# Final RMSNorm, second half of the tokens: column statistics, a row rebuilt on TensorE, and two output tiles moved to GpSimd

A Trainium2 kernel in raw Bass, reviewed for correctness before it was run.

## The reference

~~~python
import math
import jax, jax.numpy as jnp
from jax import lax
import numpy as np
D_MODEL = 1024
BATCH = 1
SEQ = 512
DEPTH = 2
N_A_LAYERS = DEPTH // 2
N_B_LAYERS = DEPTH - N_A_LAYERS
S5_GROUP = 16
S5_GROUPS = D_MODEL // S5_GROUP
S5_STATE = 64
DT_MIN = 1e-3
DT_MAX = 1e-1
LAMBDA_RE_MAX = -1e-4
HEAD_DIM = 64
N_Q_HEADS = D_MODEL // HEAD_DIM
N_KV_HEADS = 4
Q_PER_KV = N_Q_HEADS // N_KV_HEADS
WINDOW = 128
BLOCK = 128
D_FF = 4 * D_MODEL
NORM_EPS = 1e-5
kernel_name = "yoco_s5_swa_sink_hybrid"
def rmsnorm(x, g):
    x32 = x.astype(jnp.float32)
    y = x32 * lax.rsqrt(jnp.mean(x32 * x32, axis=-1, keepdims=True) + NORM_EPS)
    return (y * g.astype(jnp.float32)).astype(x.dtype)
def s5_mixer(u, a_re, a_im, log_dt, b_re, b_im, c_re, c_im, d_skip, w_glu, b_glu):
    bsz, seq, _ = u.shape
    f32 = jnp.float32
    u32 = u.astype(f32)
    ug = u32.reshape(bsz, seq, S5_GROUPS, S5_GROUP)
    lam = lax.complex(jnp.minimum(a_re.astype(f32), LAMBDA_RE_MAX), a_im.astype(f32))
    dt = jnp.exp(log_dt.astype(f32))[:, None]
    lam_bar = jnp.exp(lam * dt)
    b_c = lax.complex(b_re.astype(f32), b_im.astype(f32))
    b_bar = ((lam_bar - 1.0) / lam)[:, :, None] * b_c
    bu = lax.complex(jnp.einsum('blgc,gpc->blgp', ug, jnp.real(b_bar)),
                     jnp.einsum('blgc,gpc->blgp', ug, jnp.imag(b_bar)))
    a = jnp.broadcast_to(lam_bar[None, None], (1, seq, S5_GROUPS, S5_STATE))
    def combine(left, right):
        a_l, b_l = left
        a_r, b_r = right
        return a_r * a_l, a_r * b_l + b_r
    _, states = lax.associative_scan(combine, (a, bu), axis=1)
    y = (jnp.einsum('blgp,gcp->blgc', jnp.real(states), c_re.astype(f32))
         - jnp.einsum('blgp,gcp->blgc', jnp.imag(states), c_im.astype(f32)))
    y = y.reshape(bsz, seq, D_MODEL) + d_skip.astype(f32) * u32
    y = jax.nn.gelu(y).astype(u.dtype)
    z = y @ w_glu + b_glu
    val, gate = jnp.split(z, 2, axis=-1)
    return val * jax.nn.sigmoid(gate)
def shared_kv(h, g_kv, w_kv, b_kv):
    bsz, seq, _ = h.shape
    kv = rmsnorm(h, g_kv) @ w_kv + b_kv
    k, v = jnp.split(kv, 2, axis=-1)
    return (k.reshape(bsz, seq, N_KV_HEADS, HEAD_DIM),
            v.reshape(bsz, seq, N_KV_HEADS, HEAD_DIM))
def window_blocks(t, nb):
    bsz = t.shape[0]
    tb = t.reshape(bsz, nb, BLOCK, N_KV_HEADS, HEAD_DIM)
    prev = jnp.concatenate([jnp.zeros_like(tb[:, :1]), tb[:, :-1]], axis=1)
    return jnp.moveaxis(jnp.concatenate([prev, tb], axis=2), 1, 0)
def swa_sink_attention(hn, k, v, w_q, b_q, sinks, w_o, b_o):
    bsz, seq, _ = hn.shape
    nb = seq // BLOCK
    f32 = jnp.float32
    scale = 1.0 / math.sqrt(HEAD_DIM)
    q = (hn @ w_q + b_q).reshape(bsz, nb, BLOCK, N_KV_HEADS, Q_PER_KV, HEAD_DIM)
    q = jnp.moveaxis(q, 1, 0)
    kw = window_blocks(k, nb)
    vw = window_blocks(v, nb)
    qi = jnp.arange(BLOCK)[:, None]
    kj = jnp.arange(2 * BLOCK)[None, :]
    diff = qi + BLOCK - kj
    band = (diff >= 0) & (diff < WINDOW)
    sink = sinks.astype(f32).reshape(N_KV_HEADS, Q_PER_KV)[None, :, :, None]
    def block_fn(args):
        n, qb, kb, vb = args
        s = jnp.einsum('bqkgd,bskd->bkgqs', qb.astype(f32), kb.astype(f32)) * scale
        valid = band & ((n - 1) * BLOCK + kj >= 0)
        s = jnp.where(valid, s, -jnp.inf)
        m = jnp.maximum(jnp.max(s, axis=-1), sink)
        p = jnp.exp(s - m[..., None])
        denom = jnp.sum(p, axis=-1) + jnp.exp(sink - m)
        o = jnp.einsum('bkgqs,bskd->bqkgd', p / denom[..., None], vb.astype(f32))
        return o.astype(hn.dtype)
    o = lax.map(block_fn, (jnp.arange(nb), q, kw, vw))
    o = jnp.moveaxis(o, 0, 1).reshape(bsz, seq, N_Q_HEADS * HEAD_DIM)
    return o @ w_o + b_o
def sq_relu_mlp(h, w_in, w_out):
    return jnp.square(jax.nn.relu(h @ w_in)) @ w_out
def setup_inputs(seed: int = 0) -> dict:
    key = jax.random.key(seed)
    ks = jax.random.split(key, 26)
    f32 = jnp.float32
    nrm = lambda k, shape, s: jax.random.normal(k, shape, f32) * s
    G, P, GC, D = S5_GROUPS, S5_STATE, S5_GROUP, D_MODEL
    HQ = N_Q_HEADS * HEAD_DIM
    HKV = N_KV_HEADS * HEAD_DIM
    x = jax.random.normal(ks[0], (BATCH, SEQ, D), f32)
    norm_mix = 1.0 + nrm(ks[1], (DEPTH, D), 0.02)
    norm_mlp = 1.0 + nrm(ks[2], (DEPTH, D), 0.02)
    norm_kv = 1.0 + nrm(ks[3], (D,), 0.02)
    norm_final = 1.0 + nrm(ks[4], (D,), 0.02)
    s5_a_re = -0.5 + nrm(ks[5], (N_A_LAYERS, G, P), 0.01)
    s5_a_im = (jnp.pi * jnp.arange(P, dtype=f32))[None, None, :] + nrm(ks[6], (N_A_LAYERS, G, P), 0.01)
    s5_log_dt = jax.random.uniform(ks[7], (N_A_LAYERS, G), f32, math.log(DT_MIN), math.log(DT_MAX))
    s5_b_re = nrm(ks[8], (N_A_LAYERS, G, P, GC), (2.0 * GC) ** -0.5)
    s5_b_im = nrm(ks[9], (N_A_LAYERS, G, P, GC), (2.0 * GC) ** -0.5)
    s5_c_re = nrm(ks[10], (N_A_LAYERS, G, GC, P), P ** -0.5)
    s5_c_im = nrm(ks[11], (N_A_LAYERS, G, GC, P), P ** -0.5)
    s5_d = nrm(ks[12], (N_A_LAYERS, D), 1.0)
    s5_w_glu = nrm(ks[13], (N_A_LAYERS, D, 2 * D), D ** -0.5)
    s5_b_glu = nrm(ks[14], (N_A_LAYERS, 2 * D), 0.01)
    w_kv = nrm(ks[15], (D, 2 * HKV), D ** -0.5)
    b_kv = nrm(ks[16], (2 * HKV,), 0.01)
    w_q = nrm(ks[17], (N_B_LAYERS, D, HQ), D ** -0.5)
    b_q = nrm(ks[18], (N_B_LAYERS, HQ), 0.01)
    sinks = nrm(ks[19], (N_B_LAYERS, N_Q_HEADS), 0.5)
    w_o = nrm(ks[20], (N_B_LAYERS, HQ, D), HQ ** -0.5)
    b_o = nrm(ks[21], (N_B_LAYERS, D), 0.01)
    w_mlp_in = nrm(ks[22], (DEPTH, D, D_FF), D ** -0.5)
    w_mlp_out = nrm(ks[23], (DEPTH, D_FF, D), D_FF ** -0.5)
    return {"x": x, "norm_mix": norm_mix, "norm_mlp": norm_mlp, "norm_kv": norm_kv,
            "norm_final": norm_final, "s5_a_re": s5_a_re, "s5_a_im": s5_a_im,
            "s5_log_dt": s5_log_dt, "s5_b_re": s5_b_re, "s5_b_im": s5_b_im,
            "s5_c_re": s5_c_re, "s5_c_im": s5_c_im, "s5_d": s5_d, "s5_w_glu": s5_w_glu,
            "s5_b_glu": s5_b_glu, "w_kv": w_kv, "b_kv": b_kv, "w_q": w_q, "b_q": b_q,
            "sinks": sinks, "w_o": w_o, "b_o": b_o, "w_mlp_in": w_mlp_in,
            "w_mlp_out": w_mlp_out}
def reference(x, norm_mix, norm_mlp, norm_kv, norm_final, s5_a_re, s5_a_im, s5_log_dt,
              s5_b_re, s5_b_im, s5_c_re, s5_c_im, s5_d, s5_w_glu, s5_b_glu, w_kv, b_kv,
              w_q, b_q, sinks, w_o, b_o, w_mlp_in, w_mlp_out):
    h = x
    k = v = None
    for layer in range(DEPTH):
        if layer < N_A_LAYERS:
            hn = rmsnorm(h, norm_mix[layer])
            h = h + s5_mixer(hn, s5_a_re[layer], s5_a_im[layer], s5_log_dt[layer],
                             s5_b_re[layer], s5_b_im[layer], s5_c_re[layer], s5_c_im[layer],
                             s5_d[layer], s5_w_glu[layer], s5_b_glu[layer])
        else:
            if layer == N_A_LAYERS:
                k, v = shared_kv(h, norm_kv, w_kv, b_kv)
            bi = layer - N_A_LAYERS
            hn = rmsnorm(h, norm_mix[layer])
            h = h + swa_sink_attention(hn, k, v, w_q[bi], b_q[bi], sinks[bi], w_o[bi], b_o[bi])
        h = h + sq_relu_mlp(rmsnorm(h, norm_mlp[layer]), w_mlp_in[layer], w_mlp_out[layer])
    return rmsnorm(h, norm_final)
_drawn_inputs = setup_inputs
def setup_inputs(seed=0):
    import zlib
    import numpy as np
    out = dict(_drawn_inputs(seed))
    spreads = {}
    factors = {'norm_mix': 6.371,
     'norm_kv': 8.0,
     'norm_final': 8.074,
     's5_a_re': 64.0,
     's5_b_glu': 8.0,
     'b_kv': 46.775,
     'b_q': 8.0,
     'sinks': 64.0,
     'b_o': 46.278}
    for name, (base, spread) in spreads.items():
        noise = np.random.default_rng([zlib.crc32(name.encode()), seed]).standard_normal(out[name].shape)
        drawn = base * np.exp(spread * noise) if base else spread * noise
        out[name] = __import__('jax').numpy.asarray(drawn.astype(out[name].dtype))
    for name, factor in factors.items():
        out[name] = (out[name] * factor).astype(out[name].dtype)
    return out
~~~

## The kernel before

This version passed the check below.

Parts that the change does not touch are left out, as marked.

~~~python
from contextlib import ExitStack
import numpy as np
import concourse.bass as bass
from concourse import mybir
F32 = mybir.dt.float32
F32R = mybir.dt.float32r
ALU = mybir.AluOpType
ACT = mybir.ActivationFunctionType
AX = mybir.AxisListType
P = 128
D = 1024
L = 512
KT = D // P
FF = 4 * D
HALF = L // 2
HK = KT // 2
FB = FF // (HK * P)
PAIRS = 2 * (FB - 1)
N_OUT = FB - 2
EPS = 1e-5
J = 8
NK = L // J
C = 16
G = D // C
S = 64
GP = G // 2
OCT = 8
NO = G // OCT
OGP = OCT // 2
HD = 64
DEEP = 3
NQ = 16
NKV = 4
BLK = 128
NBLK = L // BLK
QUADS = 4
LAM_MAX = -1e-4
MLP_OUT, MLP_LAST = HK, HK + N_OUT * HK
MLP_UNITS = MLP_LAST + KT
U_GLU = 0
U_MLP = (U_GLU + 2 * KT, U_GLU + 2 * KT + MLP_UNITS + 4 + 2 * KT)
U_KV = U_MLP[0] + MLP_UNITS
U_Q = U_KV + 4
U_O = U_Q + KT
NU = U_MLP[1] + MLP_UNITS
assert U_O + KT == U_MLP[1] and U_GLU == 0 and NU % 4 == 0
OUT_TILES = N_OUT * KT
B_GLU = 0
B_MLP = (U_MLP[0], U_MLP[1] + OUT_TILES // 2)
B_KV, B_Q, B_O = (u + OUT_TILES // 2 for u in (U_KV, U_Q, U_O))
B_LAST = MLP_LAST + OUT_TILES // 2
OUT_SPLIT = MLP_OUT + 2
N_SPLIT = 2 * 2 * N_OUT
U_SIDE, N_SIDE = U_O + HK, 2 * HK
# ... lines 55 to 59 left out
RAW_OF = {A11: 1, A12: 2, S1: 3, A22: 4, S2: 5, S3: 0}
SUM_OF = {S1: 1, S2: 2, S3: 1, S4: 3}
FIRST, FOURTH, SECOND, THIRD, LAST = (A11, A12), (S1, A22), (S2,), (S3,), (S4,)
HEAD = (FIRST, SECOND, THIRD, FOURTH, LAST)
HEAD_S4 = 2
T1, T3, T2, T4 = range(4)
PRM = {}
# ... lines 67 to 70 left out
N_PRM = _at
NPOW = J + 1
CST = {}
# ... lines 74 to 77 left out
N_CST = _at
LAM = {}
_at = 0
for _name, _n in (("a_re", GP), ("a_im", GP), ("log_dt", GP), ("pow", NPOW), ("chunk", NK)):
    LAM[_name] = (_at, _at + _n)
    _at += _n
N_LAM = _at
COL = {}
_at = 0
for _name, _n in (("b_val", KT), ("b_gate", KT), ("g_mlp0", KT), ("g_kv", KT), ("g_q", KT), ("g_mlp1", KT),
                  ("g_out", KT), ("b_k", 2), ("b_q", KT), ("b_o", KT), ("b_v", NKV * HD), ("sink", NQ)):
    COL[_name] = (_at, _at + _n)
    _at += _n
N_COL = _at
H_MLP = (KT, KT + OUT_TILES + KT + KT)
SETUP_ARG, SETUP_EXP, SETUP_PH, SETUP_INV, SETUP_L, SETUP_X, SETUP_MS = 3, 2, 6, 9, 15, 28, 32
SETUP_LAG0, SETUP_R8, SETUP_TURN, SETUP_RSTD = 3, 6, 10, 11
T_DMA = 16 * J
WARM = (5, 1, 2)
H_FIRST = KT - 3
FIRST_ROUNDS = (NO - 4, NO - 3)
STAT_A = (1, 3, 4, 5)
TWO_PI = 6.283185
PI_ = 3.1415925
ROUND = 1.5 * 2.0 ** 23
def build(nc, panels, pairs, xu_d, x_d, lam_d, turns_d, prm_d, dd_d, cst_d, mask_d, col_d, out_d):
    ctx = ExitStack()
    with ctx:
        def sb(name, shape, dt=F32, where=ctx):
            return where.enter_context(nc.sbuf_tensor(name, shape, dt))
        def sem(name):
            return ctx.enter_context(nc.semaphore(name))
        ps = ctx.enter_context(nc.psum_tensor("ps", [P, 8, 512], F32))
        cst = sb("cst", [P, N_CST])
        sb("to_line_h", [P, 96])
        before = ExitStack()
        sb("h_first", [P, H_FIRST, L], where=before)
        w_2 = sb("w_2", [P, 2, OGP, J + 1, C], where=before)
        before.close()
# ... lines 117 to 124 left out
        k_im = sb("k_im", [P, 2, OGP, J, C], where=early)
        k_both = sb("k_both", [P, OGP, J, C], where=early)
        rs = sb("rs", [P, 2, OGP, NK], where=early)
        early.close()
        w_hi = sb("w_hi", [P, 4, D], F32R)
        w_lo = sb("w_lo", [P, 4, D], F32R)
        col = sb("col", [P, N_COL])
        acc = sb("acc", [P, L])
        rstd = sb("rstd", [P, L])
        rcol = sb("rcol", [P, NBLK])
        scol = sb("scol", [P, NBLK])
        t1 = sb("t1", [P, L])
        t2 = sb("t2", [P, 2, L])
        gate_sb = sb("gate_sb", [P, 2])
        eps = sb("eps", [P, 1])
        minus = sb("minus", [P, P], F32R)
        y_ps = ps.rearrange("p b n -> p (b n)")[:, 2 * L + 2 * P:3 * L + 2 * P]
        sq_sum = ps[:, 4, :]
        stats_of = (ps[:, 4, :], ps[:, 7, :], ps[:, 4, :])
        phases = (t1[:], t2[:, 0], t2[:, 1], acc[:])
        setup = ExitStack()
        small = sb("small", [P, 16, GP], where=setup)
        mag_arg = sb("mag_arg", [P, GP, NPOW], where=setup)
        ph_turn = sb("ph_turn", [P, GP, NPOW], where=setup)
        sin_l = sb("sin_l", [P, GP, NPOW], where=setup)
        cos_l = sb("cos_l", [P, GP, NPOW], where=setup)
        x_tmp = sb("x_tmp", [P, 2, GP, J], where=setup)
        x_im = sb("x_im", [P, GP, J], where=setup)
        squares = sb("squares", [P, 2, OCT * NK], where=setup)
        setup.close()
        s5 = ExitStack()
        sb("hid0_hi", [P, KT - 2, L], where=s5)
        k_even = sb("k_even", [C, 4, 2, P], where=s5)
        sb("hid0_lo", [P, KT - 2, L], where=s5)
        k_odd = sb("k_odd", [C, 4, 2, P], where=s5)
        lam = sb("lam", [P, N_LAM], where=s5)
        xy = sb("xy", [P, G, NK], where=s5)
# ... lines 162 to 231 left out
        t_mm, k_mm, b_mm, y_mm = sem("t_mm"), sem("k_mm"), sem("b_mm"), sem("y_mm")
        v_evac, k_evac = sem("v_evac"), sem("k_evac")
        rot, st_done = sem("rot"), sem("st_done")
        t_in = [sem("toep_in0"), sem("toep_in1")]
        gelu_done, y_turned, y_rest, negated = sem("gelu_done"), sem("y_turned"), sem("y_rest"), sem("negated")
        y_hi, y_lo = sem("y_hi"), sem("y_lo")
        sig_done, glu_val = sem("sig_done"), sem("glu_val")
        h_added, sq_tmp, sq_acc = sem("h_added"), sem("sq_tmp"), sem("sq_acc")
        n_hi, n_lo = sem("n_hi"), sem("n_lo")
        stat_mm, stat_v, stat_a = sem("stat_mm"), sem("stat_v"), sem("stat_a")
        stat_col_mm, stat_c, out_rstd = sem("stat_col_mm"), sem("stat_c"), sem("out_rstd")
        hid_t, hid_sq, hid_hi, hid_lo = sem("hid_t"), sem("hid_sq"), sem("hid_hi"), sem("hid_lo")
        kv_done = sem("kv_done")
        q_done, s_mm, s_masked, m_step = sem("q_done"), sem("s_mm"), sem("s_masked"), sem("m_step")
        p_exp, rden_done, p_norm = sem("p_exp"), sem("rden_done"), sem("p_norm")
        pt_mm, pt_v, pt_a = sem("pt_mm"), sem("pt_v"), sem("pt_a")
        o_mm, ot_hi, ot_lo = sem("o_mm"), sem("ot_hi"), sem("ot_lo")
        out_t, out_s = sem("out_tile"), sem("out_stored")
        def wait(eng, s, value):
            if not (isinstance(value, int) and value <= 0):
                eng.wait_ge(s, value)
        def C_(name):
            a, b = CST[name]
            return cst[:, a:b]
        def LM(name):
            a, b = LAM[name]
            return lam[:, a:b]
        def COLS(name):
            a, b = COL[name]
            return col[:, a:b]
        def PR(name):
            a, b = PRM[name]
            return prm[:, a:b]
        def octet(t, o):
            return t[:, o * OGP * C:(o + 1) * OGP * C].rearrange("p (g c) -> p g c", c=C)
        def pairs_of(o):
            return slice(o * OGP, (o + 1) * OGP)
# ... lines 269 to 301 left out
        def _(sp):
# ... lines 303 to 346 left out
                    load_pair(n0 + n)
                    load(base + 2 * n + 5, base + 2 * n + 6)
                load(base + 2 * PAIRS + 4, base + MLP_UNITS)
            load(4, 8)
            wait(sp, y_lo, KT)
            wait(sp, unit_done, U_GLU + 2)
            load_pair(0)
            load(8, U_MLP[0])
            load_mlp(0)
            load(U_KV, U_KV + 4)
            wait(sp, unit_done, U_KV + 1)
            sp.dma_start(mask[:], mask_d).then_inc(s_mask, 16)
            load(U_Q, U_Q + 4)
            load_pair(PAIRS)
            load(U_Q + 4, U_MLP[1])
            load_mlp(1)
            for c in range(2):
                cols = slice(c * L // 2, (c + 1) * L // 2)
                for m in range(0, KT, 2):
                    wait(sp, out_t, KT * c + m + 2)
                    sp.dma_start(out_d[m:m + 2, :, cols].rearrange("m p t -> p m t"), h[:, m:m + 2, cols]).then_inc(out_s, 16)
            sp.wait_ge(out_s, 16 * KT)
        @block.gpsimd
        def _(pool):
            mul, add, sub = ALU.mult, ALU.add, ALU.subtract
            tt = nc.gpsimd.tensor_tensor
            def gate():
                nc.gpsimd.tensor_tensor(gate_sb[:, 0:1], gate_sb[:, 1:2], gate_sb[:, 1:2], ALU.mult)
            nc.gpsimd.memset(gate_sb[:], 0.0)
            def weights_mul(o, parts=range(3)):
                wait(pool, w_done, 2 * o)
                factors = ((c_sum, l_re), (PR("c_re"), l_dif), (PR("c_im"), l_sum))
                for i in parts:
                    c, l = factors[i]
                    tt(w_mul[:, i, :, 1:], octet(c, o).unsqueeze(2).to_broadcast([P, OGP, J, C]),
                       l[:, pairs_of(o), 1:].unsqueeze(3).to_broadcast([P, OGP, J, C]), mul).then_inc(w_part, 1)
            def weights_sum(o):
                pool.wait_ge(w_part, 3 * o + 3)
                wait(pool, y_mm, o - 2)
                for ri, (a, b) in enumerate(((0, 2), (1, 0))):
                    tt(w_ri[o % 3][:, ri, :, 1:].rearrange("p g j c -> p g (j c)"),
                       w_mul[:, a, :, 1:].rearrange("p g j c -> p g (j c)"),
                       w_mul[:, b, :, 1:].rearrange("p g j c -> p g (j c)"), sub).then_inc(w_done, 1)
            def project_im(o):
                wait(pool, p_done, 2 * o - 2)
                tt(k_im[:, o % 2], octet(PR("b_re"), o).unsqueeze(2).to_broadcast([P, OGP, J, C]),
                   x_dif[:, pairs_of(o), :].unsqueeze(3).to_broadcast([P, OGP, J, C]), mul).then_inc(k_part, 1)
            def inputs(o):
                part = xy[:, o * OCT:(o + 1) * OCT, :]
                tt(part, part, rstd_u[:, 0].unsqueeze(1).to_broadcast([P, OCT, NK]), mul).then_inc(u_done, 1)
            nc.gpsimd.memset(p_0[:], 0.0).then_inc(zeroed, 1)
            nc.gpsimd.memset(st[:], 0.0).then_inc(zeroed, 1)
            wait(pool, s_lam, 16)
            nc.gpsimd.tensor_scalar(small[:, 1], LM("a_re"), LAM_MAX, 0.0, ALU.min, add).then_inc(clamped, 1)
            wait(pool, setup_v, SETUP_ARG)
            nc.gpsimd.memset(toep[:], 0.0).then_inc(zeroed, 1)
            nc.gpsimd.memset(decay[:, :, 0:1], 0.0).then_inc(zeroed, 1)
            wait(pool, setup_v, SETUP_INV)
            wait(pool, clamped, 1)
            tt(small[:, 5], small[:, 1], small[:, 8], mul).then_inc(scaled, 1)
            tt(small[:, 2], LM("a_im"), small[:, 8], mul).then_inc(scaled, 1)
            tt(small[:, 4], LM("a_im"), small[:, 8], mul).then_inc(scaled, 1)
            pool.wait_ge(scaled, 2)
            nc.gpsimd.tensor_scalar(small[:, 3], small[:, 2], -1.0, 0.0, mul, add).then_inc(scaled, 1)
            wait(pool, s_prm, 16)
            tt(PR("b_im"), PR("b_im"), PR("g"), mul).then_inc(setup_p, 1)
            tt(PR("b_re"), PR("b_re"), PR("g"), mul).then_inc(setup_p, 1)
            pool.wait_ge(setup_p, 2)
            tt(b_sum, PR("b_re"), PR("b_im"), add).then_inc(setup_p, 1)
            tt(c_sum[:], PR("c_re"), PR("c_im"), add).then_inc(setup_p, 1)
            wait(pool, setup_v, SETUP_L)
            pool.wait_ge(setup_p, 4)
            weights_mul(0, (0,))
            wait(pool, setup_v, SETUP_X)
            project_im(0)
            project_im(1)
            weights_mul(0, (1, 2))
            weights_sum(0)
            wait(pool, setup_a, SETUP_RSTD)
            inputs(0)
            wait(pool, s_dd, 16)
            tt(dd[:, 0], dd[:, 0], dd[:, 1], mul).then_inc(setup_p, 1)
            weights_mul(1)
            weights_sum(1)
            inputs(1)
            wait(pool, s_cst, 16)
            nc.gpsimd.tensor_scalar(minus[:], ident, -1.0, 0.0, mul, add).then_inc(negated, 1)
            project_im(2)
            weights_mul(2)
            weights_sum(2)
            inputs(2)
            for o in range(3, NO):
# ... lines 439 to 441 left out
                inputs(o)
            wait(pool, w_done, 2 * NO)
            def split(u):
                s = u % 4
                pool.wait_ge(raw_in[s % 2], 16 * (u // 2 + 1))
                wait(pool, unit_done, u - 3)
                if u >= len(FIRST_ROUNDS):
                    gate()
                    nc.gpsimd.tensor_scalar(w_hi[:, s, :], raw[:, s % 2, :], 1.0, 0.0, ALU.mult, ALU.add
                                            ).then_inc(w_hi_done, 1)
                pool.wait_ge(w_hi_done, nth_split(u) + 1)
                nc.gpsimd.tensor_tensor(w_lo[:, s, :], raw[:, s % 2, :], w_hi[:, s, :].bitcast(F32),
                                        ALU.subtract).then_inc(w_split, 1)
            split(0)
            split(1)
            wait(pool, p_done, 2 * NO)
            split(2)
            wait(pool, st_done, 2 * NO)
            for u in range(3, NU):
                if not by_vector(u):
                    split(u)
        @block.scalar
        def _(a):
            act_fn = nc.scalar.activation
            wait(a, s_lam, 16)
            act_fn(small[:, 0], LM("log_dt"), ACT.Exp).then_inc(setup_a, 1)
            wait(a, clamped, 1)
            act_fn(re2_ps, small[:, 1], ACT.Square).then_inc(setup_a, 1)
            act_fn(small[:, 7], LM("a_im"), ACT.Square).then_inc(setup_a, 1)
            wait(a, setup_v, SETUP_EXP)
            act_fn(tanh_ps[:, 1], tanh_ps[:, 0], ACT.Tanh, scale=0.5).then_inc(setup_a, 1)
            act_fn(mag_ps, mag_arg[:], ACT.Exp).then_inc(setup_a, 1)
            a.wait_ge(setup_a, 5)
            act_fn(r8[:], mag_ps[:, :, J:J + 1].rearrange("p g a -> p (g a)"), ACT.Copy).then_inc(setup_a, 1)
            wait(a, setup_v, SETUP_PH)
            act_fn(cos_l[:], ph_ps, ACT.Sin, scale=PI_).then_inc(setup_a, 1)
            act_fn(sin_l[:], ph_ps, ACT.Sin, scale=TWO_PI).then_inc(setup_a, 1)
            a.wait_ge(setup_a, 7)
            act_fn(sq_ps, cos_l[:], ACT.Square).then_inc(setup_a, 1)
            act_fn(turn8[:], ph_ps[:, :, J:J + 1].rearrange("p g a -> p (g a)"), ACT.Copy).then_inc(setup_a, 1)
            def lag0_weights(o):
                wait(a, y_mm, o - 2)
                for ri, c in enumerate(("c_re", "c_im")):
                    act_fn(w_ri[o % 3][:, ri, :, 0, :], octet(PR(c), o), ACT.Copy, scale=1.0 - 2.0 * ri).then_inc(w_lag0, 1)
            a.wait_ge(setup_a, SETUP_R8)
            act_fn(decay[:, :, 1:], r8[:].unsqueeze(2).to_broadcast([P, GP, NK - 1]), ACT.Copy).then_inc(decayed, 1)
            wait(a, turn_mm, 1)
            act_fn(turn_t[:], ps[0:8, 3, :], ACT.Copy).then_inc(turn_copied, 1)
            wait(a, s_prm, 16)
            for o in range(NO):
# ... lines 492 to 497 left out
            def frame(c):
                wait(a, frame_v, 2 * c + 2)
                pairs = slice(8 * c, 8 * c + 8)
                phase = phases[c].rearrange("p (g k) -> p g k", k=NK)
                act_fn(sink_[:, pairs], phase, ACT.Sin, scale=TWO_PI).then_inc(frame_a, 1)
                act_fn(cosk[:, pairs], phase, ACT.Sin, scale=PI_).then_inc(frame_a, 1)
                a.wait_ge(frame_a, 4 * c + 2)
                act_fn(cosk[:, pairs], cosk[:, pairs], ACT.Square).then_inc(frame_a, 1)
                a.wait_ge(frame_a, 4 * c + 3)
                act_fn(cosk[:, pairs], cosk[:, pairs], ACT.Copy, scale=-2.0, bias=1.0).then_inc(frame_a, 1)
            def copy_p(o):
                wait(a, p_done, 2 * o + 2)
                wait(a, zeroed, 3)
                wait(a, k_mm, o)
                for e in range(2):
                    r = slice(64 * e, 64 * e + 64)
                    act_fn(p_0[r, :, :, e, 0:C], p_ri[r, o % 2, :, :, 0, :], ACT.Copy).then_inc(p_copied, 1)
            def evacuate_v(o):
                wait(a, t_mm, o + 1)
                wait(a, b_mm, o - 1)
                act_fn(v_ri[:, o % 2].rearrange("p r g n -> p r (g n)"), ps[:, 0:2, :], ACT.Copy).then_inc(v_evac, 1)
            def evacuate_k(o):
                wait(a, k_mm, o + 1)
                wait(a, t_in[o % 2], T_DMA * (o // 2))
                for x in range(4):
                    act_fn(k_out[o % 2][:, x].rearrange("c g n -> c (g n)"), ps[32 * x:32 * x + C, 2, 0:2 * P],
                           ACT.Copy).then_inc(k_evac, 1)
            def gelu(o):
                wait(a, y_mm, o + 1)
# ... lines 527 to 529 left out
            def y_to_hi(o):
                wait(a, y_turned, o + 1)
                act_fn(hid[:, 0, 0, o, :], ps[:, 7, :], ACT.Copy).then_inc(y_hi, 1)
            def y_to_lo(o):
                wait(a, y_rest, o + 1)
                if o == NO - 2:
                    wait(a, t_in[1], T_DMA * NO // 2)
                act_fn(hid[:, 0, 1, o, :], ps[:, 7, :], ACT.Copy).then_inc(y_lo, 1)
            copy_p(0)
            wait(a, setup_v, SETUP_MS)
            act_fn(rstd_u[:, 0], rstd_u[:, 1], ACT.Sqrt).then_inc(setup_a, 1)
            evacuate_v(0)
            frame(0)
# ... lines 543 to 546 left out
            for o in range(NO):
# ... lines 548 to 564 left out
                if o in FIRST_ROUNDS:
                    u = FIRST_ROUNDS.index(o)
                    wait(a, raw_in[u], 16)
                    act_fn(w_hi[:, u, :], raw[:, u, :], ACT.Copy).then_inc(w_hi_done, 1)
            gelu(NO - 1)
            y_to_lo(NO - 2)
# ... lines 571 to 605 left out
            def root(n):
                wait(a, stat_v, 2 * n + 2)
                act_fn(rstd[:], stats_of[n], ACT.Sqrt).then_inc(stat_a, 1)
            wait(a, s_h, 32)
            wait(a, s_col, 16)
            for m in range(KT):
# ... lines 612 to 614 left out
                act_fn(t2[:, m % 2, :], ps[:, 2 * (m % 2) + 1, :], ACT.Sigmoid,
                       bias=COLS("b_gate")[:, m:m + 1]).then_inc(sig_done, 1)
                a.wait_ge(h_added, m + 1)
                norm_hi(0, m, [("g_mlp0", act)])
# ... lines 619 to 622 left out
            def mlp(layer):
# ... lines 624 to 626 left out
                for m in range(HK):
# ... lines 628 to 630 left out
                    a.wait_ge(first_sq, HK * layer + m + 1)
                    act_fn(hid[:, 0, 0, m, :], low, ACT.Copy).then_inc(hid_hi, 1)
                def square(p, i, tile, at):
                    a.wait_ge(relu_done, 2 * p + i + 1)
                    act_fn(tile, tile, ACT.Square).then_inc(squared, 1)
                    a.wait_ge(squared, 2 * p + i + 1)
                    act_fn(hid[:, 0, 0, at, :], tile, ACT.Copy).then_inc(hid_hi, 1)
                def o_round(pp, q, j):
                    a.wait_ge(raw_in[j], 16 * (base // 2 + OUT_SPLIT // 2 + pp + 1))
                    a.wait_ge(unit_done, base + OUT_SPLIT + 2 * pp + j - 3)
                    act_fn(w_hi[:, (2 * (q + 1) + j) % 4, :], raw[:, j, :], ACT.Copy).then_inc(o_hi_done, 1)
                def step(pp, q, beside=True, following=True):
                    p = n0 + pp
                    at = HK * ((q // 2 + 1) % 2) + 2 * (q % 2)
                    a.wait_ge(prod_done, 7 * p + 1)
                    a.wait_ge(joined, 4 + 4 * p)
                    act_fn(acc[:], x1, ACT.Copy).then_inc(u1_done, 1)
                    if following:
                        s_round(p + 1, FIRST, 7 * p + 2)
# ... lines 650 to 656 left out
                    a.wait_ge(hid_lo, FB * HK * layer + HK + 2 * pp - 1)
                    act_fn(sum_n2, wz[:, :, main], ACT.Copy).then_inc(wz_copied, 1)
                    a.wait_ge(prod_done, 7 * p + 5)
                    a.wait_ge(joined, 4 + 4 * p + 1)
                    act_fn(acc[:], x1, ACT.Copy).then_inc(u2_done, 1)
                    if following:
                        s_round(p + 1, SECOND, 7 * p + 5)
# ... lines 664 to 677 left out
                for m in range(KT // 2 if layer else KT):
                    a.wait_ge(bank_free, 4 + U0 + m + 1)
                    norm_hi(2 * layer + 1, m, [] if layer else [("g_kv", act), ("g_q", hid[:, 1])])
                if layer:
                    for c in range(2):
                        for m in range(KT // 2, KT):
                            half_square(U0, c, m)
                            if c == 1 and m == KT // 2:
                                deviation(0)
                    deviation(1)
            def half_square(U0, c, m):
                cols = slice(c * L // 2, (c + 1) * L // 2)
                a.wait_ge(bank_free, 4 + U0 + KT // 2 * c + m + 1)
                a.wait_ge(sq_acc, 3 * (KT - 1) + (3 * c if m > KT // 2 + 1 else 0) + m - 2)
                act_fn(t2[:, m % 2, cols], h[:, m, cols], ACT.Square).then_inc(sq_tmp, 1)
            def deviation(c):
                cols = slice(c * L // 2, (c + 1) * L // 2)
                a.wait_ge(stat_mm, 4 + c)
                act_fn(rstd[:, cols], ps[:, 7, cols], ACT.Sqrt, scale=1.0 / D, bias=eps[:, 0:1]).then_inc(stat_a, 1)
            mlp(0)
            root(1)
            wait(a, stat_c, 2)
            act_fn(rcol[:], scol[:], ACT.Sqrt).then_inc(stat_a, 1)
            def exps(Q):
                u, n, r = Q // NBLK, Q % NBLK, Q % DEEP
                a.wait_ge(m_step, 2 * Q + 2)
                at = slice(window(n).start, 2 * BLK + 1)
                for j in range(4):
                    act_fn(s_sb[:, r, j, at], s_sb[:, r, j, at], ACT.Exp, bias=negm[:, r, j:j + 1],
                           accum_out=den[:, r, j:j + 1]).then_inc(p_exp, 1)
            def norm_p(Q):
                u, n, r = Q // NBLK, Q % NBLK, Q % DEEP
                a.wait_ge(rden_done, Q + 1)
                for j in range(4):
                    act_fn(s_sb[:, r, j, window(n)], s_sb[:, r, j, window(n)], ACT.Copy,
                           scale=rden[:, r, j:j + 1]).then_inc(p_norm, 1)
            def turned(Q):
                u, n, q = Q // NBLK, Q % NBLK, Q % 2
                a.wait_ge(pt_mm, Q + 1)
                act_fn(pT[:, q, 0:2].rearrange("p t b n -> p t (b n)")[:, :, window(n)],
                       ps[:, 4, :].rearrange("p (t m) -> p t m", t=2)[:, :, window(n)], ACT.Copy).then_inc(pt_a, 1)
            def o_hi(Q):
                u, n, q = Q // NBLK, Q % NBLK, Q % 2
                a.wait_ge(o_mm, Q + 1)
                act_fn(hid[:, 0, 0, 2 * u:2 * u + 2, bass.ds(n * BLK, BLK)],
                       ps[:, 6 + q, 0:256].rearrange("p (t n) -> p t n", t=2),
                       ACT.Copy).then_inc(ot_hi, 1)
            def next_pair(Q):
                for blocks in {QUADS * NBLK: HEAD[:1], QUADS * NBLK + 1: HEAD[1:4], QUADS * NBLK + 2: HEAD[4:]}.get(Q, ()):
                    head_round(PAIRS, blocks)
            skewed([(norm_p, 1), (o_hi, 3), (turned, 2), (exps, 0), (next_pair, None)])
            for m in range(KT):
                u = U_SIDE + m
                a.wait_ge(raw_in[u % 2], 16 * (u // 2 + 1))
                a.wait_ge(unit_done, u - 3)
                act_fn(w_hi[:, u % 4, :], raw[:, u % 2, :], ACT.Copy).then_inc(o_hi_done, 1)
                a.wait_ge(bank_free, 4 + B_O + m + 1)
                norm_hi(2, m, [("g_mlp1", act)])
# ... lines 736 to 739 left out
        def _(v):
# ... lines 741 to 753 left out
            def over_j(t):
                return t.unsqueeze(2).to_broadcast([P, GP, J])
            nc.vector.memset(eps[:], EPS).then_inc(bank_free, 4)
            nc.vector.memset(rcol[:], 0.0).then_inc(joined, 4)
            nc.vector.memset(scol[:], 0.0).then_inc(o_split, 2)
            wait(v, s_lam, 16)
            im, dt = LM("a_im"), in_sb(0)
# ... lines 761 to 792 left out
            link(ts(numer[:, 1::2], twice(lim_ps[:, :, 1:2].rearrange("p g a -> p (g a)")), 1.0, None, mul))
            wait(v, scaled, 4)
            link(tt(by_re, numer[:, 0:3], in_sb(5).unsqueeze(1).to_broadcast([P, 3, GP]), mul))
            link(tt(by_im, numer[:, 1:4], small[:, 2:5], mul))
# ... lines 797 to 976 left out
            def mlp(layer):
# ... lines 978 to 1151 left out
                                square_sum(1, m - 1)
                            low_half(KT + 2 * m + 1, "g_kv", act, m)
                    if layer == 0:
                        square_sum(1, KT - 1)
                        for m in range(2):
                            low_half(KT + 2 * m + 2, "g_q", hid[:, 1], m)
                def half_output(c, m):
                    cols = slice(c * L // 2, (c + 1) * L // 2)
                    v.wait_ge(unit_done, U0 + KT // 2 * c + m + 1)
                    tt(h[:, m, cols], ps[:, (m + shift) % 4, cols], h[:, m, cols], ALU.add).then_inc(bank_free, 1)
                    if m < KT - 1:
                        at = 3 * (KT - 1) + 3 * c + m
                        v.wait_ge(sq_tmp, 3 * KT + KT // 2 * c + m + 1)
                        v.wait_ge(sq_acc, at - 1)
                        tt((acc if m == KT - 2 else sq_sum)[:, cols], sq_sum[:, cols], t2[:, m % 2, cols], ALU.add
                           ).then_inc(sq_acc, 1)
                def scaled(c, tiles):
                    cols = slice(c * L // 2, (c + 1) * L // 2)
                    if tiles[0] == 0:
                        wait(v, stat_a, STAT_A[3] + c)
                        nc.vector.reciprocal(rstd[:, cols], rstd[:, cols]).then_inc(out_rstd, 1)
                        v.wait_ge(out_rstd, c + 1)
                    for m in tiles:
                        stt(h[:, m, cols], h[:, m, cols], COLS("g_out")[:, m:m + 1], rstd[:, cols], ALU.mult, ALU.mult
                            ).then_inc(out_t, 1)
                last_output()
                if layer:
                    v.wait_ge(h_added, n0 + OUT_TILES + KT // 2)
                    for m in range(KT // 2, KT):
                        half_output(0, m)
                    half_output(1, 4)
                    scaled(0, range(0, 4))
                    half_output(1, 5)
                    scaled(0, range(4, KT))
                    half_output(1, 6)
                    half_output(1, 7)
                    scaled(1, range(KT))
            mlp(0)
            inverse(1, cols=True)
            for m in range(2, KT):
                low_half(KT + 2 * m + 2, "g_q", hid[:, 1], m)
            wait(v, stat_a, STAT_A[1])
            for t in range(2):
                wait(v, unit_done, U_KV + t + 1)
                wait(v, kv_done, t)
                tt(t1[:], ps[:, t, :], rstd[:], ALU.mult).then_inc(bank_free, 1)
                wait(v, bank_free, 4 + B_KV + t + 1)
                ts(kT[:, t, :], t1[:], COLS("b_k")[:, t:t + 1], None, ALU.add).then_inc(kv_done, 1)
            wait(v, unit_done, U_KV + 4)
            for n in range(NBLK):
                stt(v_sb[:, n, :], ps[:, 2 + n // 2, (n % 2) * 2 * P:(n % 2 + 1) * 2 * P], rcol[:, n:n + 1],
                    COLS("b_v"), ALU.mult, ALU.add).then_inc(kv_done, 1)
            v.wait_ge(kv_done, 2 + NBLK)
            v.sem_inc(bank_free, 2)
            wait(v, kv_done, 2 + NBLK)
            def queries(m):
                v.wait_ge(unit_done, U_Q + 1 + m)
                tt(t1[:], ps[:, query_bank(m), :], rstd[:], ALU.mult).then_inc(bank_free, 1)
                v.wait_ge(bank_free, 4 + B_Q + 1 + m)
                ts(qT[:, m, :], t1[:], COLS("b_q")[:, m:m + 1], HD ** -0.5, ALU.add, ALU.mult).then_inc(q_done, 1)
                v.wait_ge(q_done, m + 1)
            queries(0)
            queries(1)
            wait(v, s_mask, 16)
            def sinks(Q):
                u, n, r = Q // NBLK, Q % NBLK, Q % DEEP
                sink = COLS("sink")[:, 4 * u:4 * u + 4]
                ts(s_sb[:, r, :, 2 * BLK:], sink.unsqueeze(2), 1.0, None, ALU.mult).then_inc(m_step, 1)
            def maxima(Q):
                u, n, r = Q // NBLK, Q % NBLK, Q % DEEP
# ... lines 1222 to 1230 left out
            def denominators(Q):
                u, n, r = Q // NBLK, Q % NBLK, Q % DEEP
                v.wait_ge(p_exp, 4 * Q + 4)
                nc.vector.reciprocal(rden[:, r], den[:, r]).then_inc(rden_done, 1)
            def turned(Q):
                u, n, q = Q // NBLK, Q % NBLK, Q % 2
                v.wait_ge(pt_mm, Q + 1)
                ts(pT[:, q, 2:4].rearrange("p t b n -> p t (b n)")[:, :, window(n)],
                   ps[:, 5, :].rearrange("p (t m) -> p t m", t=2)[:, :, window(n)], 1.0, None, ALU.mult).then_inc(pt_v, 1)
            def o_low(Q):
                u, n, q = Q // NBLK, Q % NBLK, Q % 2
# ... lines 1242 to 1280 left out
        def _(pe):
# ... lines 1282 to 1465 left out
            def mlp(layer):
# ... lines 1467 to 1500 left out
                U0, B0 = base + MLP_LAST, vb + B_LAST
                def last_near(s, tiles=range(HK)):
                    unit(U0 + s, s, hid[:, 0], None, tiles, bank=(s + shift) % 4, free=(bank_free, B0 + s + 1))
                def step(pp, q, gaps):
# ... lines 1505 to 1532 left out
                def outs(pp, q):
                    return [lambda j=j: out_tile(pp, q, j) for j in range(4)]
                wait(pe, stat_a, STAT_A[2 * layer])
                pe.wait_ge(t_lo, 2 * HK * (layer + 1))
                pe.wait_ge(s_split, 7 * p0 + 7)
# ... lines 1538 to 1552 left out
            def final(U0, B0, x, shift):
                for c in range(2):
                    cols = slice(c * L // 2, (c + 1) * L // 2)
                    for s in range(4):
                        U = U0 + 4 + s
                        pe.wait_ge(*split_of(U))
                        pe.wait_ge(bank_free, B0 + 4 + s + 1 + 4 * c)
                        to = ps[:, (s + shift) % 4, cols]
                        for k in range(KT):
                            w = slice(k * P, (k + 1) * P)
                            mm(to, w_hi[:, s, w], x[:, 0, k, cols], start=(k == 0), stop=False)
                            mm(to, w_hi[:, s, w], x[:, 1, k, cols], start=False, stop=False)
                            last = mm(to, w_lo[:, s, w], x[:, 0, k, cols], start=False, stop=(k == KT - 1))
                        last.then_inc(unit_done, 1)
                        if c == 1 and s == 0:
                            half_stats(0)
                half_stats(1)
            def half_stats(c):
                cols = slice(c * L // 2, (c + 1) * L // 2)
                wait(pe, sq_acc, 3 * (KT - 1) + 3 * c + KT - 2)
                wait(pe, stat_a, STAT_A[3] - 1 + c)
                mm(ps[:, 7, cols], ones, acc[:, cols], start=True, stop=False)
                wait(pe, sq_tmp, 4 * KT + KT // 2 * c)
                mm(ps[:, 7, cols], ones, t2[:, (KT - 1) % 2, cols], start=False, stop=True).then_inc(stat_mm, 1)
            paired(U_GLU, 0, hid[:, 0], (y_lo, 1), range(6, KT - 1))
            rest_y(NO - 1)
            paired(U_GLU, 0, hid[:, 0], (y_lo, 1), range(KT - 1, KT))
            paired(U_GLU + 2, 2, hid[:, 0], (y_lo, 1))
            units(2 * KT - 4, U_GLU + 4, hid[:, 0], 0, B_GLU + 4)
            mlp(0)
            for t in range(2):
                unit(U_KV + t, t, act, (n_lo, KT + 1, 1), free=(bank_free, B_KV + t + 1))
                if t == 0:
                    stats(1)
                    column_stats()
            pe.wait_ge(*split_of(U_KV + 3))
            wait(pe, bank_free, B_KV + 4)
            for n in range(NBLK):
                tok = slice(n * P, (n + 1) * P)
                out = ps[:, 2 + n // 2, (n % 2) * 2 * P:(n % 2 + 1) * 2 * P].rearrange("p (a m) -> p a m", a=2)
                for k in range(KT):
                    w = slice(k * P, (k + 1) * P)
# ... lines 1595 to 1597 left out
            last.then_inc(unit_done, 2)
            def query_unit(m, tiles):
                free = 4 + B_KV + m + 1 if m < 2 else 4 + B_KV + 4 if m < 4 else 4 + B_Q + m - 1
                unit(U_Q + m, m % 4, hid[:, 1], (n_lo, 2 * KT + 1, 1), tiles, bank=query_bank(m), free=(bank_free, free))
            def out_unit(m, tiles):
                free = ((bank_free, B_O + m + 3), (bank_free, B_O + m + 3), (s_masked, QUADS * NBLK),
                        (s_masked, QUADS * NBLK))[m]
                wait(pe, ot_lo, NBLK * (tiles[-1] // 2 + 1))
                unit(U_O + m, m, hid[:, 0], None, tiles, bank=(m + 2) % 4, free=free)
            first_half, second_half = range(0, KT // 2), range(KT // 2, KT)
# ... lines 1608 to 1678 left out
def kernel(**inputs):
# ... lines 1680 to 1752 left out
    aps = [nc.dram_tensor(k, v.shape, F32, kind="ExternalInput").ap() for k, v in arrays.items()]
    out = nc.dram_tensor("out", (KT, P, L), F32, kind="ExternalOutput").ap()
# ... lines 1755 to 1758 left out
~~~

## The change

The change shortens the tail of the kernel. For the last 256 tokens the sums of squares are taken with tokens on partitions, so the square root and reciprocal act on two columns instead of a 256-wide row. TensorE then spreads the two columns back over all partitions by multiplying an all-ones matrix with a scaled identity, and VectorE scales tiles 2 to 7 straight from that PSUM row. ScalarE copies the row to `rstd` so that GpSimd, which cannot read PSUM, can finish tiles 0 and 1, which it has already multiplied by `g_out`.

~~~diff
--- before.py
+++ after.py
@@ -94,8 +94,9 @@
 SETUP_LAG0, SETUP_R8, SETUP_TURN, SETUP_RSTD = 3, 6, 10, 11
 T_DMA = 16 * J
 WARM = (5, 1, 2)
 H_FIRST = KT - 3
+BY_POOL = 2
 FIRST_ROUNDS = (NO - 4, NO - 3)
 STAT_A = (1, 3, 4, 5)
 TWO_PI = 6.283185
 PI_ = 3.1415925
@@ -139,8 +140,9 @@
         eps = sb("eps", [P, 1])
         minus = sb("minus", [P, P], F32R)
         y_ps = ps.rearrange("p b n -> p (b n)")[:, 2 * L + 2 * P:3 * L + 2 * P]
         sq_sum = ps[:, 4, :]
+        out_row = ps[:, 6, 0:HALF]
         stats_of = (ps[:, 4, :], ps[:, 7, :], ps[:, 4, :])
         phases = (t1[:], t2[:, 0], t2[:, 1], acc[:])
         setup = ExitStack()
         small = sb("small", [P, 16, GP], where=setup)
@@ -246,8 +248,10 @@
         p_exp, rden_done, p_norm = sem("p_exp"), sem("rden_done"), sem("p_norm")
         pt_mm, pt_v, pt_a = sem("pt_mm"), sem("pt_v"), sem("pt_a")
         o_mm, ot_hi, ot_lo = sem("o_mm"), sem("ot_hi"), sem("ot_lo")
         out_t, out_s = sem("out_tile"), sem("out_stored")
+        on_diagonal, row_done, row_copied = sem("on_diagonal"), sem("row_done"), sem("row_copied")
+        out_g, out_p = sem("out_scaled"), sem("out_by_pool")
         def wait(eng, s, value):
             if not (isinstance(value, int) and value <= 0):
                 eng.wait_ge(s, value)
         def C_(name):
@@ -361,10 +365,13 @@
             load(U_Q + 4, U_MLP[1])
             load_mlp(1)
             for c in range(2):
                 cols = slice(c * L // 2, (c + 1) * L // 2)
-                for m in range(0, KT, 2):
-                    wait(sp, out_t, KT * c + m + 2)
+                for m in (2, 4, 0, 6) if c else (0, 2, 4, 6):
+                    if c and m < BY_POOL:
+                        wait(sp, out_p, 1)
+                    else:
+                        wait(sp, out_t, KT * c + m + 2 - (BY_POOL if c else 0))
                     sp.dma_start(out_d[m:m + 2, :, cols].rearrange("m p t -> p m t"), h[:, m:m + 2, cols]).then_inc(out_s, 16)
             sp.wait_ge(out_s, 16 * KT)
         @block.gpsimd
         def _(pool):
@@ -459,8 +466,15 @@
             wait(pool, st_done, 2 * NO)
             for u in range(3, NU):
                 if not by_vector(u):
                     split(u)
+            own = h[:, 0:BY_POOL, HALF:]
+            pool.wait_ge(sq_tmp, 3 * KT + BY_POOL)
+            for m in range(BY_POOL):
+                nc.gpsimd.tensor_scalar(own[:, m], own[:, m], COLS("g_out")[:, m:m + 1], 0.0, mul, add).then_inc(out_g, 1)
+            pool.wait_ge(out_g, BY_POOL)
+            pool.wait_ge(row_copied, 1)
+            tt(own, own, rstd[:, HALF:].unsqueeze(1).to_broadcast([P, BY_POOL, HALF]), mul).then_inc(out_p, 1)
         @block.scalar
         def _(a):
             act_fn = nc.scalar.activation
             wait(a, s_lam, 16)
@@ -692,9 +706,14 @@
                 act_fn(t2[:, m % 2, cols], h[:, m, cols], ACT.Square).then_inc(sq_tmp, 1)
             def deviation(c):
                 cols = slice(c * L // 2, (c + 1) * L // 2)
                 a.wait_ge(stat_mm, 4 + c)
-                act_fn(rstd[:, cols], ps[:, 7, cols], ACT.Sqrt, scale=1.0 / D, bias=eps[:, 0:1]).then_inc(stat_a, 1)
+                if c == 0:
+                    act_fn(rstd[:, cols], ps[:, 7, cols], ACT.Sqrt, scale=1.0 / D, bias=eps[:, 0:1]).then_inc(stat_a, 1)
+                    return
+                act_fn(scol[:, 0:2], ps[:, 7, 0:2], ACT.Sqrt, scale=1.0 / D, bias=eps[:, 0:1]).then_inc(stat_a, 1)
+                a.wait_ge(row_done, 1)
+                act_fn(rstd[:, cols], out_row, ACT.Copy).then_inc(row_copied, 1)
             mlp(0)
             root(1)
             wait(a, stat_c, 2)
             act_fn(rcol[:], scol[:], ACT.Sqrt).then_inc(stat_a, 1)
@@ -1166,14 +1185,22 @@
                         tt((acc if m == KT - 2 else sq_sum)[:, cols], sq_sum[:, cols], t2[:, m % 2, cols], ALU.add
                            ).then_inc(sq_acc, 1)
                 def scaled(c, tiles):
                     cols = slice(c * L // 2, (c + 1) * L // 2)
-                    if tiles[0] == 0:
-                        wait(v, stat_a, STAT_A[3] + c)
+                    if c == 0 and tiles[0] == 0:
+                        wait(v, stat_a, STAT_A[3])
                         nc.vector.reciprocal(rstd[:, cols], rstd[:, cols]).then_inc(out_rstd, 1)
-                        v.wait_ge(out_rstd, c + 1)
+                        v.wait_ge(out_rstd, 1)
+                    elif c == 1:
+                        wait(v, stat_a, STAT_A[3] + 1)
+                        nc.vector.reciprocal(rcol[:, 0:2], scol[:, 0:2]).then_inc(out_rstd, 1)
+                        v.wait_ge(out_rstd, 2)
+                        tt(t1[:, 0:HALF].rearrange("p (n k) -> p n k", n=2), ident.unsqueeze(1).to_broadcast([P, 2, P]),
+                           rcol[:, 0:2].unsqueeze(2).to_broadcast([P, 2, P]), mul).then_inc(on_diagonal, 1)
+                        v.wait_ge(row_done, 1)
+                    row = out_row if c else rstd[:, cols]
                     for m in tiles:
-                        stt(h[:, m, cols], h[:, m, cols], COLS("g_out")[:, m:m + 1], rstd[:, cols], ALU.mult, ALU.mult
+                        stt(h[:, m, cols], h[:, m, cols], COLS("g_out")[:, m:m + 1], row, ALU.mult, ALU.mult
                             ).then_inc(out_t, 1)
                 last_output()
                 if layer:
                     v.wait_ge(h_added, n0 + OUT_TILES + KT // 2)
@@ -1184,9 +1211,9 @@
                     half_output(1, 5)
                     scaled(0, range(4, KT))
                     half_output(1, 6)
                     half_output(1, 7)
-                    scaled(1, range(KT))
+                    scaled(1, range(BY_POOL, KT))
             mlp(0)
             inverse(1, cols=True)
             for m in range(2, KT):
                 low_half(KT + 2 * m + 2, "g_q", hid[:, 1], m)
@@ -1570,11 +1597,23 @@
             def half_stats(c):
                 cols = slice(c * L // 2, (c + 1) * L // 2)
                 wait(pe, sq_acc, 3 * (KT - 1) + 3 * c + KT - 2)
                 wait(pe, stat_a, STAT_A[3] - 1 + c)
-                mm(ps[:, 7, cols], ones, acc[:, cols], start=True, stop=False)
-                wait(pe, sq_tmp, 4 * KT + KT // 2 * c)
-                mm(ps[:, 7, cols], ones, t2[:, (KT - 1) % 2, cols], start=False, stop=True).then_inc(stat_mm, 1)
+                if c == 0:
+                    mm(ps[:, 7, cols], ones, acc[:, cols], start=True, stop=False)
+                    wait(pe, sq_tmp, 4 * KT)
+                    mm(ps[:, 7, cols], ones, t2[:, (KT - 1) % 2, cols], start=False, stop=True).then_inc(stat_mm, 1)
+                    return
+                tokens = [slice(HALF + n * P, HALF + (n + 1) * P) for n in range(2)]
+                for n in range(2):
+                    mm(ps[:, 7, n:n + 1], acc[:, tokens[n]], ones[:, 0:1], start=(n == 0), stop=False, skip_group_check=True)
+                wait(pe, sq_tmp, 4 * KT + KT // 2)
+                for n in range(2):
+                    last = mm(ps[:, 7, n:n + 1], t2[:, (KT - 1) % 2, tokens[n]], ones[:, 0:1], start=False, stop=(n == 1),
+                              skip_group_check=True)
+                last.then_inc(stat_mm, 1)
+                wait(pe, on_diagonal, 1)
+                mm(out_row, ones, t1[:, 0:HALF], start=True, stop=True).then_inc(row_done, 1)
             paired(U_GLU, 0, hid[:, 0], (y_lo, 1), range(6, KT - 1))
             rest_y(NO - 1)
             paired(U_GLU, 0, hid[:, 0], (y_lo, 1), range(KT - 1, KT))
             paired(U_GLU + 2, 2, hid[:, 0], (y_lo, 1))
~~~

## The check

The check is the build for the chip, then a run in the instruction-level simulator with its race detector on. The run must end, and the outputs must be finite and agree with the reference within bounds. The ways it can end:

A. it passes
B. a data race: two accesses to the same memory (SBUF, PSUM or DRAM) that nothing orders, a PSUM bank conflict among them
C. a semaphore race: a wait that different increments can meet, or an increment or clear that is not ordered with a wait and can change what the wait sees
D. deadlock or hang: instructions wait on each other for ever, whether the build finds the cycle, the simulator stops, or the run times out
E. NaN or inf turns up in an output or on the way
F. wrong values: finite, but they differ from the reference by more than the check allows
G. a read of memory that was never written or still holds another tile's data, or an access out of bounds
H. the build refuses the kernel: no space, an operand or instruction that the hardware rules do not allow, or a check of the builder such as low-precision accumulation
I. the chip stops the program with an error

## The review, before the run

**Column sums, bank 7.** `wait(pe, stat_a, STAT_A[3] - 1 + c)` is 5 for c=1, so `deviation(0)` has finished reading bank 7 before it is rewritten. `start=(n == 0)` clears the written bits of the whole bank on all four quadrants. Column 1's first matmul therefore overwrites, and both `t2` matmuls add. `acc` is covered by `sq_acc` ≥ 30 and `t2[:, 1]` by `sq_tmp` ≥ 36, as before. `skip_group_check` depends on the `mm` helper, which is not shown.

**Semaphore counts.**
- `stat_mm` reaches 5 once, on `last`.
- `stat_a` reaches 6 on the `scol` square root, which matches `STAT_A[3] + 1`.
- `out_rstd` goes 1, then 2.
- `out_t` is 8 after the first half and 14 at the end. The stores wait for 10, 12 and 14, and tiles 0 and 1 wait for `out_p`.
- Eight stores give 128 on `out_s`.

**Deadlock.** The chain is PE `stat_mm`, ACT `stat_a`, DVE `on_diagonal`, PE `row_done`, then ACT and DVE, then Pool through `row_copied`. It has no cycle. Pool's new work follows its last `split`, so nothing waits behind it.

**`h[:, 0:2, HALF:]`.** ScalarE's squares of tiles 0 and 1 give `sq_tmp` = 26, which is Pool's wait `3 * KT + BY_POOL`. DVE's final add precedes those squares through `bank_free`. DVE now skips these tiles for c=1, and the c=0 work uses other columns. The in-place second pass waits on `out_g`. `col` is covered transitively by ScalarE's `s_col` wait.

**Reused scratch.** The earlier uses of `scol`, `rcol` and `t1` are behind the `stat_c`, `kv_done` and final-unit chains. `rstd[:, HALF:]` is overwritten only after `row_done`, which follows DVE's last use of the old row.

**Layout and numerics.** `t1[q, n*128+k] = ident[q,k] * rcol[q,n]`. All-ones times that puts 1/std of token HALF+j in column j on every partition, in the right order. Each sum has one non-zero term. `stt` takes one PSUM input, which is legal. Multiplying by `g_out` before the reciprocal deviation changes only rounding.

**Bank 6, the least trusted place.** `out_row = ps[:, 6, 0:HALF]` gets one write, ending in `row_done`. Two engines then wait on the same value:
- ScalarE: `a.wait_ge(row_done, 1)`, then `act_fn(rstd[:, cols], out_row, ACT.Copy)`.
- VectorE: `v.wait_ge(row_done, 1)`, then six `stt` calls with `row = out_row`.

Nothing orders ScalarE's read against VectorE's. `row_copied` is waited on only by Pool. Both start on the same increment, over all 128 partitions of one bank, and VectorE stays on that bank for six instructions, so overlap is almost certain.

No byte is written, so this is not a classic race. However, the Trainium skill's page "PSUM — Partial Sum Buffer" says two different engines in one bank and quadrant at once collide, ScalarE read against VectorE read included.

The older code respects banks where it shows. The PE waits for `deviation(0)` before writing bank 7, although that version wrote other columns. `turned` gives ScalarE bank 4 and VectorE bank 5. This is the only visible place where both engines are released onto one bank together. A VectorE wait on `row_copied`, or reading `rstd` there, would close it.

The remaining doubt is whether the detector counts two reads as a bank conflict. If it counts only pairs with a write, the version should pass.

Chances: A 0.38, B 0.49, C 0.02, D 0.02, E 0.01, F 0.04, G 0.01, H 0.03, I 0.00.

Forecast: B

## The result

The version failed with a data race.

~~~text
PsumBankConflict: PSUM bank conflict (core 0): Activation READ(ps) and the earlier DVE READ(ps) both use PSUM bank 6, partitions 0-31, and nothing orders them: the earlier instruction is DVE instruction #1154 and engine Activation is only synchronized with DVE instructions through #1148. Two engines may not access one 2048-byte PSUM bank within the same 32-partition quadrant at the same time, reads included and whether or not their bytes overlap (here partitions 0-127 on DVE and 0-127 on Activation): the bank is one single-ported RAM per partition and the hardware does not arbitrate. On trn2 the NEFF runs to completion and NRT reports TRAINIUM_NC_ERROR_TYPE_PSUM_COLLISION (NRT_EXEC_COMPLETED_WITH_ERR, code 1004), a colliding read can return corrupted data and a colliding Activation or DVE write is mostly dropped; measured for every pairing of a PE write, an Activation read or write and a DVE read or write in one block, clean across quadrants and across banks. Order the two with a semaphore wait, or put them on different banks. (neuron-cc's scheduler fences such pairs, in a pass concourse does not run; Tile serializes the accesses to each PSUM bank.)
Prior Instruction I-4999 : DVE TensorScalarPtr out=[dt.float32@h_set+3840:[[4096, 128], [1, 256]]] in=[dt.float32@h_set+3840:[[4096, 128], [1, 256]], dt.float32@col_set+55:[[346, 128], [1, 1]], dt.float32@ps_set+3072:[[4096, 128], [1, 256]]] op0=AluOpType.mult reverse0=False op1=AluOpType.mult reverse1=False apply_transpose=False is_tensor_scalar_addr=False is_scalar_tensor_tensor=True is_tensor_tensor_scan=False negate_second_output=False  update:S[out_tile]++1
Current Instruction I-2530 : ACT Activation wait:S[row_done]>=1 out=[dt.float32@rstd_set+256:[[512, 128], [1, 256]]] in=[dt.float32@ps_set+3072:[[4096, 128], [1, 256]], 0, 1, 0] func=ActivationFunctionType.Copy  update:S[row_copied]++1
~~~

## The repair

A later version passed the same check. Against the failing version:

~~~diff
--- before.py
+++ after.py
@@ -135,19 +135,18 @@
         rcol = sb("rcol", [P, NBLK])
         scol = sb("scol", [P, NBLK])
         t1 = sb("t1", [P, L])
         t2 = sb("t2", [P, 2, L])
         gate_sb = sb("gate_sb", [P, 2])
         eps = sb("eps", [P, 1])
         minus = sb("minus", [P, P], F32R)
         y_ps = ps.rearrange("p b n -> p (b n)")[:, 2 * L + 2 * P:3 * L + 2 * P]
         sq_sum = ps[:, 4, :]
-        out_row = ps[:, 6, 0:HALF]
         stats_of = (ps[:, 4, :], ps[:, 7, :], ps[:, 4, :])
         phases = (t1[:], t2[:, 0], t2[:, 1], acc[:])
         setup = ExitStack()
         small = sb("small", [P, 16, GP], where=setup)
         mag_arg = sb("mag_arg", [P, GP, NPOW], where=setup)
         ph_turn = sb("ph_turn", [P, GP, NPOW], where=setup)
         sin_l = sb("sin_l", [P, GP, NPOW], where=setup)
         cos_l = sb("cos_l", [P, GP, NPOW], where=setup)
         x_tmp = sb("x_tmp", [P, 2, GP, J], where=setup)
@@ -705,20 +704,20 @@
                 a.wait_ge(sq_acc, 3 * (KT - 1) + (3 * c if m > KT // 2 + 1 else 0) + m - 2)
                 act_fn(t2[:, m % 2, cols], h[:, m, cols], ACT.Square).then_inc(sq_tmp, 1)
             def deviation(c):
                 cols = slice(c * L // 2, (c + 1) * L // 2)
                 a.wait_ge(stat_mm, 4 + c)
                 if c == 0:
                     act_fn(rstd[:, cols], ps[:, 7, cols], ACT.Sqrt, scale=1.0 / D, bias=eps[:, 0:1]).then_inc(stat_a, 1)
                     return
                 act_fn(scol[:, 0:2], ps[:, 7, 0:2], ACT.Sqrt, scale=1.0 / D, bias=eps[:, 0:1]).then_inc(stat_a, 1)
-                a.wait_ge(row_done, 1)
-                act_fn(rstd[:, cols], out_row, ACT.Copy).then_inc(row_copied, 1)
+                a.wait_ge(row_done, 2)
+                act_fn(rstd[:, cols], ps[:, 5, 0:HALF], ACT.Copy).then_inc(row_copied, 1)
             mlp(0)
             root(1)
             wait(a, stat_c, 2)
             act_fn(rcol[:], scol[:], ACT.Sqrt).then_inc(stat_a, 1)
             def exps(Q):
                 u, n, r = Q // NBLK, Q % NBLK, Q % DEEP
                 a.wait_ge(m_step, 2 * Q + 2)
                 at = slice(window(n).start, 2 * BLK + 1)
                 for j in range(4):
@@ -1191,19 +1190,19 @@
                         nc.vector.reciprocal(rstd[:, cols], rstd[:, cols]).then_inc(out_rstd, 1)
                         v.wait_ge(out_rstd, 1)
                     elif c == 1:
                         wait(v, stat_a, STAT_A[3] + 1)
                         nc.vector.reciprocal(rcol[:, 0:2], scol[:, 0:2]).then_inc(out_rstd, 1)
                         v.wait_ge(out_rstd, 2)
                         tt(t1[:, 0:HALF].rearrange("p (n k) -> p n k", n=2), ident.unsqueeze(1).to_broadcast([P, 2, P]),
                            rcol[:, 0:2].unsqueeze(2).to_broadcast([P, 2, P]), mul).then_inc(on_diagonal, 1)
                         v.wait_ge(row_done, 1)
-                    row = out_row if c else rstd[:, cols]
+                    row = ps[:, 6, 0:HALF] if c else rstd[:, cols]
                     for m in tiles:
                         stt(h[:, m, cols], h[:, m, cols], COLS("g_out")[:, m:m + 1], row, ALU.mult, ALU.mult
                             ).then_inc(out_t, 1)
                 last_output()
                 if layer:
                     v.wait_ge(h_added, n0 + OUT_TILES + KT // 2)
                     for m in range(KT // 2, KT):
                         half_output(0, m)
                     half_output(1, 4)
@@ -1606,19 +1605,20 @@
                 tokens = [slice(HALF + n * P, HALF + (n + 1) * P) for n in range(2)]
                 for n in range(2):
                     mm(ps[:, 7, n:n + 1], acc[:, tokens[n]], ones[:, 0:1], start=(n == 0), stop=False, skip_group_check=True)
                 wait(pe, sq_tmp, 4 * KT + KT // 2)
                 for n in range(2):
                     last = mm(ps[:, 7, n:n + 1], t2[:, (KT - 1) % 2, tokens[n]], ones[:, 0:1], start=False, stop=(n == 1),
                               skip_group_check=True)
                 last.then_inc(stat_mm, 1)
                 wait(pe, on_diagonal, 1)
-                mm(out_row, ones, t1[:, 0:HALF], start=True, stop=True).then_inc(row_done, 1)
+                for b in (6, 5):
+                    mm(ps[:, b, 0:HALF], ones, t1[:, 0:HALF], start=True, stop=True).then_inc(row_done, 1)
             paired(U_GLU, 0, hid[:, 0], (y_lo, 1), range(6, KT - 1))
             rest_y(NO - 1)
             paired(U_GLU, 0, hid[:, 0], (y_lo, 1), range(KT - 1, KT))
             paired(U_GLU + 2, 2, hid[:, 0], (y_lo, 1))
             units(2 * KT - 4, U_GLU + 4, hid[:, 0], 0, B_GLU + 4)
             mlp(0)
             for t in range(2):
                 unit(U_KV + t, t, act, (n_lo, KT + 1, 1), free=(bank_free, B_KV + t + 1))
                 if t == 0:
~~~

## Which parts matter

Each of these was run through the same check:

- only the part of the repair at lines 714 to 715 (from `a.wait_ge(row_done, 1)`) of the failing version: deadlocked ("DeadlockException: Deadlock detected! / simulate(): machine quiescent with 7 timeline(s) still parked — deadlock: /   core 0 I-2530: parked on SemWait { wait: SyncWait { sync_type: semaphore, id: 211, ant_name: Some("row_done"), wait_mode: sem_ge_imm, wait_value: Some(2), wait_reg: None }, receive_overhead_ns: 8 }")
- only the part of the repair at lines 1200 to 1200 (from `row = out_row if c else rstd[:, cols]`) of the failing version: failed with a data race, as before
- only the part of the repair at lines 1615 to 1615 (from `mm(out_row, ones, t1[:, 0:HALF], start=True, stop=True).then_inc(row_d`) of the failing version: failed with a data race, as before
- the repair without its part at lines 144 to 144 (from `out_row = ps[:, 6, 0:HALF]`) of the failing version: passed the check

## Why

The fault is one PSUM row that two engines are released to read at the same moment. `out_row = ps[:, 6, 0:HALF]` lies in bank 6. PE writes it once, in `mm(out_row, ones, t1[:, 0:HALF], start=True, stop=True).then_inc(row_done, 1)`.

Two engines wait for that single increment. ScalarE runs `a.wait_ge(row_done, 1)` and then `act_fn(rstd[:, cols], out_row, ACT.Copy)`. VectorE runs `v.wait_ge(row_done, 1)` and then six `stt` calls with `row = out_row`, for m = 2 to 7. The increment orders each reader after the matmul. It does not order the readers against each other, and `row_copied`, which ScalarE's copy raises, is waited on only by Pool.

The message can be decoded.
- `ps_set+3072` is 6 × 512, the start of bank 6, on both sides.
- On the DVE side, `h_set+3840` is 7 × 512 + 256, which is `h[:, 7, HALF:]`.
- `col_set+55` is 48 + 7, because `g_out` begins after six groups of eight columns.

The DVE instruction is therefore the m = 7 trip of `scaled(1, ...)`. The other is `deviation(1)`'s copy.

The checker says ScalarE is synchronized with DVE only through #1148. ScalarE learns of DVE's progress through PE, which waited on `on_diagonal` before writing the row. If the numbers run consecutively, #1148 is the `tt` that raises `on_diagonal`, and #1149 to #1154 are the six `stt` calls. By the same argument the other five are unordered too. The report names only the last.

The repair gives each reader its own copy of the row. PE writes bank 6 and then bank 5, with `for b in (6, 5):`, and raises `row_done` after each. VectorE still waits for 1 and reads bank 6. ScalarE waits for 2 and reads `ps[:, 5, 0:HALF]`. The two readers now use different banks, so no order between them is needed. This is a cure and does not merely quiet the check. PE's second matmul may run beside VectorE's reads, but it writes bank 5.

The runs of parts agree.
- **Lines 714–715 alone deadlock.** In code order, PE waits for `on_diagonal` and issues one matmul, which leaves `row_done` at 1. ScalarE, after its square root into `scol`, waits for 2. No second increment exists, so I-2530 stays parked.
- **Line 1615 alone** writes both banks but leaves ScalarE on bank 6, and the race remains.
- **Line 1200 alone** names the same address in another form, and the race remains.
- **The repair without line 144** passes, so deleting the name `out_row` has no effect.

By reading, the working pair is lines 714–715 and 1615 together. Those two without the rewording at 1200, keeping `out_row`, should also pass, because the VectorE address is unchanged; not run.

A smaller change would be `v.wait_ge(row_copied, 1)` before VectorE's six `stt` calls, which places them after ScalarE's copy at the cost of waiting for it; not run.

The evidence does not show how far the two engines overlapped in time. It shows that nothing kept them apart.

The column sums, the diagonal, the GpSimd scaling and the reordered stores of the same change are not in the repair, and the repaired version passes with them.

## On a chip

Very probably. The Trainium skill's page "PSUM — Partial Sum Buffer" reports that ScalarE and VectorE reads of one bank and quadrant overlapping in time raised `PSUM_COLLISION` on 20 of 20 executes (status 1004) and mostly returned wrong data. Here such data would enter `rstd` and the scaled tiles, and so the output; that the reads overlap on a chip is inferred from their shared release, not measured.

## The review in hindsight

The review named the cause and the letter. The deciding step was listing the waiters on `row_done` and asking whether anything ordered them against each other: "Nothing orders ScalarE's read against VectorE's." It then checked the bank and partitions, and that `row_copied` reaches only Pool. The message reports exactly that pair on bank 6.

Its remaining doubt was whether the detector counts two reads; the message says "reads included".

One of its suggested remedies is incomplete. "A VectorE wait on `row_copied`, or reading `rstd` there, would close it" offers `rstd` as an alternative to the wait. ScalarE writes `rstd[:, cols]` in the very copy that raises `row_copied`, so VectorE reading `rstd` after `row_done` alone would be an unordered SBUF read against that write. It needs the wait on `row_copied` as well (not run).

## What to carry to other kernels

When one semaphore increment releases two engines, list what each touches next and check the pair against each other, not only against the producer. In PSUM the unit is the bank and 32-partition quadrant, and two reads by different engines count (the Trainium skill's page "PSUM — Partial Sum Buffer"). Here a second copy in another bank removed the conflict; check that no other engine uses that bank at the time. The extra write, its increment, and the reader's new address and higher wait must arrive together: here the reader's address and wait alone deadlocked, and the extra write alone left the race.
